# A change to a kernel

A Trainium2 kernel in Tile. Each change is traced through the code before it is run; then its result is given, and at the end why.

## The inputs

From the reference program:

~~~python
D_MODEL = 1024
BATCH = 1
SEQ = 1024
DEPTH = 1
DEC_BATCH = 8
DEC_SEQ = 4
PAST_LEN = 4096
PAGE_SIZE = 128
HEAD_DIM = 64
A_HEADS = 8
A_KV_HEADS = 2
A_WINDOW = 128
B_GROUPS = ((128, 1), (512, 4), (2048, 16))
B_HEADS_PER_GROUP = 4
B_HEADS = 3 * B_HEADS_PER_GROUP
D_FF = 4 * D_MODEL
CONV_W = 3
BLOCK = 128
RMS_EPS = 1e-6
NEG_INF = -1e30
QA = A_HEADS * HEAD_DIM
KVA = A_KV_HEADS * HEAD_DIM
QB = B_HEADS * HEAD_DIM
B_OUT = B_HEADS_PER_GROUP * HEAD_DIM
IN_SPLITS = (QA, KVA, KVA, QB, QB, QB, D_MODEL, D_MODEL)
IN_COLS = QA + 2 * KVA + 3 * QB + 2 * D_MODEL
kernel_name = "hybrid_swa_sink_dilated_convffn_step"
F32 = jnp.float32
_drawn_inputs = setup_inputs
def setup_inputs(seed: int = 0) -> dict:
    key = jax.random.key(seed)
    ks = jax.random.split(key, 24)
    nrm = lambda k, shape, scale: jax.random.normal(k, shape, F32) * scale
    bh = B_HEADS_PER_GROUP
    return {
        "x_prompt": nrm(ks[0], (BATCH, SEQ, D_MODEL), 1.0),
        "x_sample": nrm(ks[1], (DEC_BATCH, DEC_SEQ, D_MODEL), 1.0),
        "cache_a_kv": nrm(ks[2], (DEPTH, DEC_BATCH, min(A_WINDOW, PAST_LEN), 2, A_KV_HEADS, HEAD_DIM), 1.0),
        "cache_b1_kv": nrm(ks[3], (DEPTH, DEC_BATCH, min(B_GROUPS[0][0], PAST_LEN), 2, bh, HEAD_DIM), 1.0),
        "cache_b2_kv": nrm(ks[4], (DEPTH, DEC_BATCH, min(B_GROUPS[1][0], PAST_LEN), 2, bh, HEAD_DIM), 1.0),
        "cache_b3_kv": nrm(ks[5], (DEPTH, DEC_BATCH, min(B_GROUPS[2][0], PAST_LEN), 2, bh, HEAD_DIM), 1.0),
        "state_conv": nrm(ks[6], (DEPTH, DEC_BATCH, CONV_W - 1, D_FF), 1.0),
        "w_in": nrm(ks[7], (DEPTH, D_MODEL, IN_COLS), D_MODEL ** -0.5),
        "sinks_a": nrm(ks[8], (DEPTH, A_HEADS), 0.5),
        "w_branch_a": nrm(ks[9], (DEPTH, QA, D_MODEL), QA ** -0.5),
        "w_branch_b": nrm(ks[10], (DEPTH, B_OUT, D_MODEL), B_OUT ** -0.5),
        "w_out": nrm(ks[11], (DEPTH, D_MODEL, D_MODEL), D_MODEL ** -0.5),
        "norm_mix_pre": 1.0 + nrm(ks[12], (DEPTH, D_MODEL), 0.05),
        "norm_mix_post": 1.0 + nrm(ks[13], (DEPTH, D_MODEL), 0.05),
        "norm_ffn_pre": 1.0 + nrm(ks[14], (DEPTH, D_MODEL), 0.05),
        "norm_ffn_post": 1.0 + nrm(ks[15], (DEPTH, D_MODEL), 0.05),
        "w_up": nrm(ks[16], (DEPTH, D_MODEL, 2 * D_FF), D_MODEL ** -0.5),
        "conv_w": nrm(ks[17], (DEPTH, CONV_W, D_FF), CONV_W ** -0.5),
        "conv_b": nrm(ks[18], (DEPTH, D_FF), 0.02),
        "w_down": nrm(ks[19], (DEPTH, D_FF, D_MODEL), D_FF ** -0.5),
    }
def setup_inputs(seed=0):
    import zlib
    import numpy as np
    out = dict(_drawn_inputs(seed))
    spreads = {}
    factors = {'conv_b': 4.753}
    for name, (base, spread) in spreads.items():
        noise = np.random.default_rng([zlib.crc32(name.encode()), seed]).standard_normal(out[name].shape)
        drawn = base * np.exp(spread * noise) if base else spread * noise
        out[name] = __import__('jax').numpy.asarray(drawn.astype(out[name].dtype))
    for name, factor in factors.items():
        out[name] = (out[name] * factor).astype(out[name].dtype)
    return out
~~~

## The kernel

This version passes the check below. Parts that the changes do not touch are left out, as marked.

~~~python
from collections import deque
from contextlib import ExitStack
import numpy as np
import concourse.bass as bass
import concourse.tile as tile
from concourse import mybir
from concourse._compat import with_exitstack
F32 = mybir.dt.float32
F32R = mybir.dt.float32r
AF = mybir.ActivationFunctionType
OP = mybir.AluOpType
AX = mybir.AxisListType
PSUM = bass.MemoryType.PSUM
D = 1024
SEQ = 1024
NS = 32
T = SEQ + NS
CH = 352
NCH = 3
KT = D // 128
FT = 32
BIG = 1e30
EPS = 1e-6
GROUPS = ((128, 1), (512, 4), (2048, 16))
def natural(t, g, pos):
    if g < 2:
        return t[:, pos:pos + 128]
    if g == 2:
        r, i = divmod(pos, 256)
        return t[:, 0:SEQ].rearrange("p (i r) -> p r i", r=4)[:, r, i:i + 128]
    s = pos // 64
    return t[:, 0:SEQ].rearrange("p (j s) -> p s j", s=16)[:, s:s + 2, :]
def split(t, g, pos):
    return t.rearrange("p (s j) -> p s j", s=2) if g == 3 else t
@with_exitstack
def trunk(ctx, tc, a):
    nc = tc.nc
    pe, act, dve, pool, sp = nc.tensor, nc.scalar, nc.vector, nc.gpsimd, nc.sync
    ctx.enter_context(tc.manual_schedule())
    const = ctx.enter_context(tc.tile_pool(name="const", bufs=1))
    wpool = ctx.enter_context(tc.tile_pool(name="wpool", bufs=1))
    cpool = ctx.enter_context(tc.tile_pool(name="cpool", bufs=1))
    tpool = ctx.enter_context(tc.tile_pool(name="tpool", bufs=1))
    spool = ctx.enter_context(tc.tile_pool(name="spool", bufs=1))
    psum = ctx.enter_context(tc.tile_pool(name="psum", bufs=8, space=PSUM))
    dram = ctx.enter_context(tc.tile_pool(name="dram", bufs=1, space=bass.MemoryType.DRAM))
    def T_(name, dt=F32, n=T):
        return tpool.tile([128, n], dt, name=name, tag="T", bufs=17, padded_shape=[128, 1074])
    def bank(name="bank", dt=F32):
        return psum.tile([128, 512], dt, name=name, tag="bank")
    def C_(name):
        return cpool.tile([128, KT, CH], F32R, name=name, tag="C", bufs=6)
    ident = const.tile([128, 128], F32, name="ident")
    gfp = const.tile([128, KT], F32, name="gfp")
    small = {}
    def tiny(name, n=1, bufs=4):
        return spool.tile([128, n], F32, name=name, tag=f"tiny_{name}", bufs=bufs, padded_shape=[128, max(n, 3)])
    def as32(ap):
        return ap.bitcast(F32)
    def w_load(src, n=1024):
        raw = wpool.tile([128, n], F32, name="raw", tag="raw", bufs=2, padded_shape=[128, 1024])
        sp.dma_start(raw, src)
        return raw
    def w_split(raw, tiles=None, eng=None):
        n = raw.shape[1]
        if tiles is None:
            h = wpool.tile([128, n], F32R, name="wh", tag="W", bufs=6, padded_shape=[128, 1024])
            l = wpool.tile([128, n], F32R, name="wl", tag="W", bufs=6, padded_shape=[128, 1024])
        else:
            h, l = tiles
        act.copy(h, raw)
        (eng or pool).tensor_tensor(l, raw, as32(h), op=OP.subtract)
        return h, l
    class Stream:
        def __init__(self, units, eng):
            self.units, self.eng = units, eng
            self.raw, self.hl = {}, {}
        def load(self, i):
            if i < len(self.units) and i not in self.raw:
                src, n, mk = self.units[i]
                self.raw[i] = w_load(src, n)
        def cut(self, i, eng=None):
            if i < len(self.units) and i not in self.hl:
                self.load(i)
                mk = self.units[i][2]
                self.hl[i] = w_split(self.raw[i], mk() if mk else None, eng or self.eng)
                self.load(i + 1)
                self.load(i + 2)
        def get(self, i):
            self.cut(i)
            return self.hl[i]
    def rstd_of(ssq, rows):
        n = ssq.shape[1]
        v, s, r, t = (tiny(x, n, 2) for x in "vsrt")
        p = slice(rows[0], rows[1])
        dve.tensor_scalar(v[p], ssq[p], 1.0 / D, EPS, op0=OP.mult, op1=OP.add)
        act.activation(s[p], v[p], AF.Sqrt)
        dve.reciprocal(r[p], s[p])
        dve.tensor_tensor(t[p], r[p], r[p], op=OP.mult)
        dve.tensor_tensor(t[p], t[p], v[p], op=OP.mult)
        dve.tensor_scalar(t[p], t[p], -0.5, 1.5, op0=OP.mult, op1=OP.add)
        dve.tensor_tensor(r[p], r[p], t[p], op=OP.mult)
        return r
    def row(name):
        g = T_("row_" + name, n=D)
        src = a[name]
        sp.dma_start(g, bass.AP(tensor=src.tensor, offset=src.offset, ap=[[0, 128], [1, D]]))
        return g
    def to_features(xn, rows, hh, hl, c0):
        r0, r1 = rows
        n = r1 - r0
        for half in range(2):
            p = bank("tr")
            pv = p.rearrange("p (k t) -> p k t", k=4)
            for k in range(4):
                kk = 4 * half + k
                pe.transpose(pv[:, k, :n], xn[r0:r1, kk * 128:(kk + 1) * 128], ident[r0:r1, r0:r1])
            oh = hh[:, 4 * half:4 * half + 4, c0:c0 + n]
            ol = hl[:, 4 * half:4 * half + 4, c0:c0 + n]
            act.copy(oh, pv[:, :, :n])
            dve.tensor_tensor(ol, pv[:, :, :n], as32(oh), op=OP.subtract)
    hT = [(C_("hh"), C_("hl")) for _ in range(NCH)]
    xs = {}
    def load_x(c):
        for i in range(3):
            n = 96 if i == 2 else 128
            t0 = c * CH + i * 128
            x = xs[c, i] = T_("x", n=D)
            sp.dma_start(x[:n], a["x"][t0:t0 + n])
    ssqs = {}
    def first_square(c, i):
        n = 96 if i == 2 else 128
        if i == 0:
            ssqs[c] = tiny("ssq", 3, 2)
            dve.memset(ssqs[c], 1.0)
        scr = T_("scr", n=D)
        act.activation(scr[:n], xs[c, i][:n], AF.Square, accum_out=ssqs[c][:n, i:i + 1])
        if i == 2:
            ssqs[c] = rstd_of(ssqs[c], (0, 128))
    def first_scale(c, i, gain):
        n = 96 if i == 2 else 128
        x = xs[c, i]
        dve.scalar_tensor_tensor(x[:n], x[:n], ssqs[c][:n, i:i + 1], gain[:n], op0=OP.mult, op1=OP.mult)
    def first_turn(c, i):
        n = 96 if i == 2 else 128
        to_features(xs.pop((c, i)), (0, n), *hT[c], i * 128)
    def product(ps, terms, mid=None, late=False):
        mm = []
        for wh, wl, xh, xl in terms:
            mm += [(wh, xh), (wl, xh), (wh, xl)]
        if late:
            mm = mm[0::3] + mm[1::3] + mm[2::3]
        for i, (w, x) in enumerate(mm):
            if mid is not None and i == len(mm) // 2:
                mid()
            pe.matmul(ps, lhsT=w, rhs=x, start=(i == 0), stop=(i == len(mm) - 1))
    def unit_terms(hl, xh, xl, nk=KT, k0=0):
        h, l = (t.rearrange("p (k c) -> p k c", c=128) for t in hl)
        return [(h[:, k0 + k], l[:, k0 + k], xh[:, k], xl[:, k]) for k in range(nk)]
    p1 = ExitStack()
    w1 = p1.enter_context(tc.tile_pool(name="w1", bufs=1))
    cfgs = [("a", 0, 0)] + [("b", g, hp) for g in (3, 2, 1) for hp in range(2)]
    order = []
    for kind, g, hp in cfgs:
        if kind == "a":
            order += [(5, "v", kind, g, hp), (4, "k", kind, g, hp)] + [(j, "q", kind, 0, j) for j in range(4)]
        else:
            o = (g - 1) * 2 + hp
            order += [(18 + o, "v", kind, g, hp), (12 + o, "k", kind, g, hp), (6 + o, "q", kind, g, hp)]
    units = [(a["w_in"][ct], 1024, None) for ct, *_ in order]
    tab_order = [(kind, g, hp) for _, what, kind, g, hp in order if what == "q"]
    ab_of = {}
    seq2 = []
    def add2(kind, j):
        seq2.append((kind, j))
        units.append((a["w_in"][24 + j] if kind == "ga" else a["w_in"][32 + j], 1024, None)
                     if kind != "y" else (a["w_ab"][j], 768, None))
    for j in (0, 1):
        add2("ga", j)
        add2("gb", j)
    for x in (("y", 0), ("ga", 2), ("y", 1), ("gb", 2), ("ga", 3), ("gb", 3)):
        add2(*x)
    for j in range(2, KT):
        add2("y", j)
        if j + 3 < KT:
            add2("ga", j + 2)
            add2("gb", j + 2)
    add2("ga", KT - 1)
    add2("gb", KT - 1)
    ws = Stream(units, dve)
    nsink = const.tile([128, 8], F32, name="nsink")
    psink = const.tile([128, 8], F32, name="psink")
    sink_s = const.tile([128, 4], F32, name="sink_s")
    sk = a["sinks"]
    def load_sinks():
        sp.dma_start(psink, bass.AP(tensor=sk.tensor, offset=sk.offset, ap=[[0, 128], [1, 8]]))
        for i in range(2):
            for h in range(4):
                sp.dma_start(sink_s[32 * h:32 * h + 32, i:i + 1],
                             bass.AP(tensor=sk.tensor, offset=sk.offset + 4 * i + h, ap=[[0, 32], [1, 1]]))
        dve.tensor_scalar(nsink, psink, -1.0, None, op0=OP.mult)
        dve.tensor_scalar(sink_s[:, 2:4], sink_s[:, 0:2], -1.0, None, op0=OP.mult)
    qkv_s = dram.tile([48, NS, 64], F32, name="qkv_s")
    o_a = [None] * 4
    run = [None, None]
    def perm_cols(dst, g, c):
        n = CH if c < 2 else CH - NS
        t0 = c * CH
        if g < 2:
            return dst[:, t0:t0 + n], (lambda s: s[:, 0:n])
        d = 4 if g == 2 else 16
        v = dst[:, 0:SEQ].rearrange("p (r i) -> p r i", r=d)[:, :, t0 // d:(t0 + n) // d]
        return v, (lambda s: s[:, 0:n].rearrange("p (i r) -> p r i", r=d))
    flip = [0]
    def evac(dst, src, scale=None, eng=None):
        flip[0] = (flip[0] + 1) % 3
        if eng == "act" or (eng is None and flip[0]):
            act.activation(dst, src, AF.Copy, scale=1.0 if scale is None else scale)
        elif scale is None:
            dve.tensor_copy(dst, src)
        else:
            dve.tensor_scalar(dst, src, scale, None, op0=OP.mult)
    def store_prompt(t, g, hp, kv):
        if g == 0:
            sp.dma_start(a["p_a"][kv], t[:, 896:1024])
        elif g == 1:
            sp.dma_start(a["p_1"][hp, kv], t[:, 896:1024])
        elif g == 2:
            sp.dma_start(a["p_2"][hp, kv].rearrange("p (r i) -> p r i", r=4),
                           t[:, 0:SEQ].rearrange("p (r i) -> p r i", r=4)[:, :, 128:256])
        else:
            sp.dma_start(a["p_3"][hp, kv], t[:, 0:SEQ])
    def store_sample(ct, kind, what, g, hp, st):
        p = bank("trs")
        pe.transpose(p[:NS, :128], st, ident)
        r = w1.tile([NS, 128], F32, name="srow", tag="srow", bufs=1)
        act.copy(r, p[:NS, :128])
        act.dma_start(qkv_s[2 * ct:2 * ct + 2].rearrange("h t d -> t h d"), r.rearrange("t (h d) -> t h d", h=2))
        if what != "q":
            o = a[("s_a", "s_1", "s_2", "s_3")[g]]
            win = o.shape[1]
            kv = 0 if what == "k" else 1
            act.dma_start(o[:, win - 4:win, kv, hp * 128:(hp + 1) * 128], r)
    def v_tokens(vT):
        vt = T_("vtok", n=SEQ)
        for half in range(2):
            p = bank("trv")
            for i in range(4):
                o = (4 * half + i) * 128
                pe.transpose(p[:, i * 128:(i + 1) * 128], vT[:, o:o + 128], ident)
            evac(vt[:, half * 512:(half + 1) * 512], p)
        return vt
# ... lines 253 to 255 left out
    def slot(g, i):
        return (i % 2) * 4 + i // 2 if g == 2 else i
    def stat_ap(t, g, s=0):
        if g == 3:
            return bass.AP(tensor=t.tensor, offset=t.offset + 4 * s, ap=[[64, 64], [8, 8], [1, 4]])
        ap = [[16, 128], [2048, 2], [1, 16]] if g == 2 else [[4, 128], [512, 8], [1, 4]]
        return bass.AP(tensor=t.tensor, offset=t.offset, ap=ap)
    def store_stat(g, hp, t):
        d = stats[g, hp] = dram.tile([SEQ, 4], F32, name=f"stat{g}{hp}")
        if g == 3:
            for s in range(2):
                sp.dma_start(stat_ap(d, 3, s), t[64 * s:64 * s + 64])
        else:
            sp.dma_start(stat_ap(d, 2), t.rearrange("p (e r) x -> p e (r x)", e=2))
    def load_stat(g, hp):
        if g == 3:
            return
        d = stats[g + 1, hp]
        t = past[hp] = w1.tile([128, 8, 4], F32, name="past", tag="past", bufs=2)
        sp.dma_start(t.rearrange("p (e r) x -> p e (r x)", e=2) if g == 2 else t, stat_ap(d, g))
    def attention(n, kind, g, hp, q, k, vt):
# ... lines 277 to 296 left out
        if kind == "b":
            had = past.pop(hp, None)
            if g > 1:
                out = w1.tile([128, 8, 4], F32, name="stat", tag="stat", bufs=2)
        def scores(i):
            s = st[i] = dict(kb=blocks[i])
            nk = 128 * len(blocks[i])
            S = [bank("S") for _ in range(2)]
# ... lines 305 to 310 left out
            P = s["P"] = w1.tile([128, 2, nk], F32, name="P", tag="P", bufs=3, padded_shape=[128, 2, 256])
# ... lines 312 to 333 left out
        def scale(i):
# ... lines 335 to 343 left out
            if old is not None:
# ... lines 345 to 353 left out
                wb = s["wb"] = w1.tile([128, 2, 64], F32, name="wb", tag="wb", bufs=2)
# ... lines 355 to 357 left out
        def turn(i):
            s = st[i]
            m = len(s["kb"])
            PT = bank("PT")
            for h in range(2):
                for j in range(m):
                    o = (h * m + j) * 128
                    pe.transpose(PT[:, o:o + 128], s["P"][:, h, j * 128:(j + 1) * 128], ident)
            yield 0.22 * m
            n = 256 * m
            PTs = s["PTs"] = w1.tile([128, n], F32, name="PTs", tag="PTs", bufs=2, padded_shape=[128, 512])
            act.copy(PTs, PT[:, :n])
        def values(i):
            s = st[i]
            m = len(s["kb"])
            O = s["O"] = bank("O")
# ... lines 374 to 396 left out
    flying = []
    waiting = deque()
    RANK = (2, 0, 1, 3)
    def attention_step():
        cost = 0.0
        if not waiting and nexts:
            waiting.extend(attention(*nexts.popleft()))
        if waiting:
            i, stages = waiting.popleft()
            flying.append([i, stages, 0])
        parts = []
# ... lines 408 to 414 left out
        for _, p in sorted(parts, key=lambda z: z[0]):
# ... lines 416 to 420 left out
    def load_tab(n):
        if n < len(tab_order) and n not in tabs:
            kind, g, hp = tab_order[n]
            tabs[n] = tab = w1.tile([128, 2, 256], F32, name="tab", tag="tab", bufs=2)
            w = 128 if g == 3 else 256
            ti = hp if kind == "a" else 4 + (g - 1) * 2 + hp
            sp.dma_start(tab[:, :, :w], a["tab_p"][ti, :, :, :w])
    SO = {}
    def sample_group(si, cts, g):
        KC = 8
        qs = w1.tile([128, 64], F32, name="qs", tag="qs", bufs=2)
        kn = w1.tile([128, 2, 4, 64], F32, name="kn", tag="kn", bufs=1)
        base, d0 = qkv_s.tensor, qkv_s.offset
        HS = NS * 64
        sp.dma_start(qs, bass.AP(tensor=base, offset=d0 + cts[0][0] * HS, ap=[[cts[0][1] * HS, 4], [64, NS], [1, 64]]))
# ... lines 436 to 444 left out
        tab = w1.tile([128, 132], F32, name="stab", tag="stab", bufs=1)
        sp.dma_start(tab, a["tab_s"][si])
        S = w1.tile([128, 132], F32, name="sS", tag="sS", bufs=1)
        NC = 128 // KC
        tiles = {}
        def load(x, i):
            t = w1.tile([128, KC, 64], F32, name="kv", tag="kv", bufs=6)
            sp.dma_start(t, a["kv_s"][si, x, :, i * KC:(i + 1) * KC])
            tiles[x, i] = t
        for i in range(4):
            load(0, i)
        for _ in range(5):
# ... lines 457 to 481 left out
        o = const.tile([128, 64], F32, name=f"so{si}", tag=f"so{si}")
# ... lines 483 to 486 left out
        def gather(t):
            part = w1.tile([128, 64], F32, name="part", tag="part", bufs=2)
            dve.tensor_reduce(part, t.rearrange("p k d -> p d k"), axis=AX.X, op=OP.add)
            dve.tensor_tensor(o, o, part, op=OP.add)
# ... lines 491 to 502 left out
    sa = const.tile([128, 2, 64], F32, name="sa")
    sb = const.tile([128, 2, 64], F32, name="sb")
    def cut_tile(src, name, n=T):
        h, l = T_(name + "h", F32R), T_(name + "l", F32R)
        act.copy(h[:, 0:n], src[:, 0:n])
        dve.tensor_tensor(l[:, 0:n], src[:, 0:n], as32(h[:, 0:n]), op=OP.subtract)
        return h, l
# ... lines 510 to 569 left out
    copies = deque(copies)
    def copy_rows():
        if copies:
            o, s = copies.popleft()
            sp.dma_start(o, s)
# ... lines 575 to 577 left out
    OA, OB = [], []
    credit = [0.0, 0.0]
    def beat(us, ratio=1.0, ratio2=1.4):
        credit[0] = min(credit[0] + us * ratio, us)
        if credit[0] > 0 and (flying or waiting or nexts):
            credit[0] -= attention_step()
        elif ends and not (flying or waiting or nexts):
            ends.popleft()()
        credit[1] = min(credit[1] + us * ratio2, 2 * us)
        while aux2 and credit[1] > 0:
            try:
                credit[1] -= next(aux2[0])
            except StopIteration:
                aux2.popleft()
# ... lines 592 to 595 left out
    g0 = row("g_mix_pre")
    sp.dma_start(ident, a["ident"])
    ws.load(0)
    ws.load(1)
    load_x(1)
    for i in range(3):
        first_square(0, i)
    pool.tensor_tensor(xs[0, 1], xs[0, 1], g0, op=OP.mult)
    ws.cut(0, pool)
    first_scale(0, 0, g0)
    first_scale(0, 2, g0)
# ... lines 607 to 609 left out
    first_turn(0, 2)
    ws.cut(1, pool)
    for i in range(3):
        first_square(1, i)
    load_x(2)
    norms = deque()
    for x in range(12):
        norms.append([])
        c, y = divmod(x, 6)
        if y < 2:
            norms[-1] += [lambda c=c, i=i: first_scale(c + 1, i, g0) for i in ((0, 1), (2,))[y]]
# ... lines 621 to 626 left out
    DT = 12 * 0.1495
    def finish_unit(ct, what, kind, g, hp, dst, stt):
        h_ = 0 if kind == "a" else hp
        store_sample(ct, kind, what, g, h_, stt)
        if what != "q":
            store_prompt(dst, g, h_, 0 if what == "k" else 1)
# ... lines 633 to 636 left out
        else:
            nexts.append((hp if kind == "a" else 10 - 2 * g + hp, kind, g, hp, dst, kvq["k"], kvq["v"]))
            if kind == "a" and hp == 3:
                for i in range(2):
                    aux2.append(sample_group(i, ((i, 2), (8 + i, 0), (10 + i, 0)), 0))
                aux2.append(sample_a())
            elif kind == "b" and hp == 1:
                o = 4 * (g - 1)
                aux2.append(sample_group(1 + g, ((12 + o, 1), (24 + o, 1), (36 + o, 1)), g))
                if g == 1:
                    aux2.append(sample_b())
    later = deque()
    def next_norm():
        for step in norms.popleft() if norms else ():
            step()
    sched = [(u, c) for c in range(NCH) for u in range(3)]
    sched += [(u, c) for u in range(3, len(order)) for c in range(NCH)]
    live = {}
    for n, (u, c) in enumerate(sched):
        ct, what, kind, g, hp = order[u]
        hl = ws.get(u)
        if c == 0:
            live[u] = (T_(what + "T", n=SEQ), w1.tile([128, NS], F32, name="stt", tag="stt", bufs=3))
        dst, stt = live[u]
        ps = bank("dense")
        pc = ps[:, 0:CH]
        product(pc, unit_terms(hl, *hT[c]), (lambda: beat(DT)) if n > 5 else next_norm, n < 6 and u == 0)
        d, sh = perm_cols(dst, g, c)
        sc = -0.125 if what == "q" else None
        evac(d, sh(pc), sc)
        if c == 2:
            evac(stt, pc[:, CH - NS:CH], sc)
        if n < 6:
            next_norm()
        if n == 0:
            ws.cut(2, pool)
        if n == 7 or (n >= 9 and c == 0):
            ws.cut(3 if n == 7 else u + 1)
            if u >= 3:
                ws.cut(u + 2)
        while later:
            later.popleft()()
        beat(DT)
        if n % 6 == 5:
            copy_rows()
        if c == 2:
            later.append(lambda z=(ct, what, kind, g, hp, dst, stt): finish_unit(*z))
    u0 = len(order)
    sig = {}
    mixed = None
    mpool = None
    def end_branch(hp):
        OB.append(cut_tile(run[hp], "ob", SEQ))
        run[hp] = None
    ends += [lambda: end_branch(0), lambda: end_branch(1)]
    raw_sig = deque()
    def end_sig():
        k = raw_sig.popleft()
        act.activation(sig[k], sig[k], AF.Sigmoid)
    wo = {}
    def wo_next():
        if len(wo) < KT:
            k = (len(wo) + 3) % KT
            tl = (T_("woh", F32R, D), T_("wol", F32R, D)) if k > 2 else None
            wo[k] = w_split(w_load(a["w_out"][k]), tl, dve)
    visits = [(n, range(NCH)) for n in range(len(seq2))]
    i = seq2.index(("y", 0))
    assert seq2[i:i + 3] == [("y", 0), ("ga", 2), ("y", 1)]
    visits[i:i + 3] = [(i, (0, 1)), (i + 1, range(NCH)), (i + 2, (0, 1)), (i, (2,)), (i + 2, (2,))]
    fed = u0 + 1
    for n, cols in visits:
        kind, j = seq2[n]
        hl = ws.get(u0 + n)
        while later:
            later.popleft()()
        if kind == "y" and j < 2:
            while flying or waiting or nexts or ends or (2 in cols and aux2):
                beat(1.0)
            while raw_sig:
                end_sig()
            if j:
                due.append(True)
            if j == 0 and 2 in cols:
                p1.close()
                mpool = ctx.enter_context(tc.tile_pool(name="mpool", bufs=1))
                mixed = mpool.tile([128, KT, T], F32, name="mixed", tag="M")
        if kind != "y":
            sig[kind, j] = T_("sig")
        for c in cols:
            cs = slice(c * CH, (c + 1) * CH)
            if kind != "y":
                ps = bank("dense")[:, 0:CH]
                product(ps, unit_terms(hl, *hT[c]), lambda: beat(DT, ratio2=1.75))
                if c == 0:
                    raw = bool(flying or waiting or nexts)
                act.activation(sig[kind, j][:, cs], ps, AF.Copy if raw else AF.Sigmoid)
                if raw and c == 2:
                    raw_sig.append((kind, j))
                beat(DT, ratio2=1.75)
                if raw_sig and not (flying or waiting or nexts):
                    end_sig()
                if (kind, j, c) == ("ga", 2, 1):
                    due.append(True)
            else:
                h, l = (t.rearrange("p (k c) -> p k c", c=128) for t in hl)
                pa = bank("dense")[:, 0:CH]
                product(pa, [(h[:, k], l[:, k], OA[k][0][:, cs], OA[k][1][:, cs]) for k in range(4)])
                beat(DT, ratio2=1.75)
                pb = bank("dense")[:, 0:CH]
                product(pb, [(h[:, 4 + k], l[:, 4 + k], OB[k][0][:, cs], OB[k][1][:, cs]) for k in range(2)])
                beat(DT / 2, ratio2=1.75)
                if j == KT - 1:
                    m = mixed[:, j, cs]
                    if c == 0:
                        y7 = T_("y7")
                    act.copy(m, pa)
                    act.copy(y7[:, cs], pb)
                else:
                    sga, sgb = sig["ga", j][:, cs], sig["gb", j][:, cs]
                    dve.tensor_tensor(sga, pa, sga, op=OP.mult)
                    dve.tensor_tensor(sgb, pb, sgb, op=OP.mult)
                    if mixed is not None:
                        cs = slice(0 if len(cols) == 1 else c * CH, (c + 1) * CH)
                        pool.tensor_tensor(mixed[:, j, cs], sig["ga", j][:, cs], sig["gb", j][:, cs], op=OP.add)
            if kind == "gb" and j == KT - 1:
                m = mixed[:, j, cs]
                dve.tensor_tensor(m, m, sig["ga", j][:, cs], op=OP.mult)
                dve.tensor_tensor(y7[:, cs], y7[:, cs], sig["gb", j][:, cs], op=OP.mult)
                dve.tensor_tensor(m, m, y7[:, cs], op=OP.add)
            if c == cols[0] and (kind, j) != ("ga", 2) and (j, cols) != (0, (2,)):
                fed += 1
                ws.cut(fed)
            if n >= len(seq2) - 2:
                wo_next()
                if c == 1:
                    wo_next()
        if n % 2:
            copy_rows()
    x2d = dram.tile([T, D], F32, name="x2d")
    while len(wo) < KT:
        wo_next()
    gpost = row("g_mix_post")
    gpre = row("g_ffn_pre")
    h2 = []
    def token_tile(i):
        c, s = divmod(i, 3)
        return c * CH + (0, 128, 224)[s], (32 if s == 2 else 0)
    def cut_mixed(i):
        t0, _ = token_tile(i)
        h, l = T_("mh", F32R, D), T_("ml", F32R, D)
        h, l = (t.rearrange("p (k t) -> p k t", k=KT) for t in (h, l))
        src = mixed[:, :, t0:t0 + 128]
        act.copy(h, src)
        (pool if i else dve).tensor_tensor(l, src, as32(h), op=OP.subtract)
        return h, l
    def post(i, ps, x):
        t0, r0 = token_tile(i)
        c, s = divmod(i, 3)
        p = slice(r0, 128)
        sq = tiny("sq", 6, 2)
        junk = bank("junk")
        for half in range(2):
            act.activation(junk, ps[half], AF.Square, accum_out=sq[:, half:half + 1])
        ssq = tiny("ssq", 1, 2)
        dve.tensor_tensor(ssq, sq[:, 0:1], sq[:, 1:2], op=OP.add)
        r = rstd_of(ssq, (0, 128))
        for half in range(2):
            hs = slice(512 * half, 512 * half + 512)
            dve.scalar_tensor_tensor(ps[half], ps[half], r, gpost[:, hs], op0=OP.mult, op1=OP.mult)
        for half in range(2):
            hs = slice(512 * half, 512 * half + 512)
            dve.tensor_tensor(x[:, hs], x[:, hs], ps[half], op=OP.add)
        sp.dma_start(x2d[t0 + r0:t0 + 128], x[p])
        sq2 = tiny("sq", 6, 2)
        for half in range(2):
            act.activation(junk, x[:, 512 * half:512 * half + 512], AF.Square, accum_out=sq2[:, half:half + 1])
        ssq2 = tiny("ssq", 1, 2)
        dve.tensor_tensor(ssq2, sq2[:, 0:1], sq2[:, 1:2], op=OP.add)
        r2 = rstd_of(ssq2, (0, 128))
        dve.scalar_tensor_tensor(x, x, r2, gpre, op0=OP.mult, op1=OP.mult)
        yield
        if s == 0:
            h2.append((C_("h2h"), C_("h2l")))
        hh, hl = h2[c]
        c0 = s * 128
        n = 128 - r0
        qs = []
        for half in range(2):
            q = bank("tr3")
            qs.append(q.rearrange("p (k t) -> p k t", k=4))
            for k in range(4):
                kk = 4 * half + k
                pe.transpose(qs[half][:, k], x[:, kk * 128:(kk + 1) * 128], ident)
        for half in range(2):
            ks = slice(4 * half, 4 * half + 4)
            act.copy(hh[:, ks, c0:c0 + n], qs[half][:, :, r0:])
        for half in range(2):
            ks = slice(4 * half, 4 * half + 4)
            dve.tensor_tensor(hl[:, ks, c0:c0 + n], qs[half][:, :, r0:], as32(hh[:, ks, c0:c0 + n]), op=OP.subtract)
        yield
    up_units = []
    for f in range(FT):
        up_units.append((a["w_up"][f], 1024, None))
        up_units.append((a["w_up"][FT + f], 1024, None))
        up_units.append((a["w_down"][f], 1024, lambda: (T_("wdh", F32R, D), T_("wdl", F32R, D))))
    us = Stream(up_units, pool)
    mhl = cut_mixed(0)
    pend = deque()
    for i in range(9):
        t0, r0 = token_tile(i)
        x = T_("x3", n=D) if i % 3 == 2 else wpool.tile([128, D], F32, name="x3", tag="raw", bufs=2)
        sp.dma_start(x, a["x"][t0:t0 + 128])
        mh, ml = mhl
        if i + 1 < 9:
            mhl = cut_mixed(i + 1)
        ps = [bank("dense") for _ in range(2)]
        for n in range(KT):
            k = (n + 3) % KT if i == 0 else n
            h, l = wo[k]
            mm = [(mh, h, 0), (mh, h, 1), (mh, l, 0), (mh, l, 1), (ml, h, 0), (ml, h, 1)]
            for m, (s, w, half) in enumerate(mm):
                pe.matmul(ps[half], lhsT=s[:, k], rhs=w[:, 512 * half:512 * half + 512],
                          start=(n == 0 and m < 2), stop=(n == KT - 1 and m >= 4))
            if n == 4 and len(pend) > 1:
                next(pend.popleft())
        if i == 8:
            us.load(0)
            us.cut(0)
        pend.append(post(i, ps, x))
        next(pend[-1])
        copy_rows()
    cws = T_("cws", n=FT * 20)
    cw = cws[:, 0:FT * 4].rearrange("p (f x) -> p f x", x=4)
    sp.dma_start(cw, a["conv"])
    stc = cws[:, FT * 4:FT * 20].rearrange("p (f x) -> p f x", x=16)
    sp.dma_start(stc, a["state"])
    sp.dma_start(gfp, a["g_ffn_post"])
    ncv = T_("ncv", n=FT * 18).rearrange("p (f x) -> p f x", x=18)
    acc = mpool.tile([128, KT, T], F32, name="acc", tag="M")
    uhl = {}
    def down(f, ct, c):
        cs = slice(c * CH, (c + 1) * CH)
        uh, ul = uhl[f]
        wh, wl = us.hl[3 * f + 2]
        ws_ = slice(ct * 128, (ct + 1) * 128)
        ps = bank("dense")[:, 0:CH]
        product(ps, [(wh[:, ws_], wl[:, ws_], uh[:, cs], ul[:, cs])])
        if f == 0:
            act.copy(acc[:, ct, cs], ps)
        else:
            dve.tensor_tensor(acc[:, ct, cs], ps, acc[:, ct, cs], op=OP.add)
    todo = deque()
    for f in range(FT):
        at, cv = T_("a", n=1074), T_("cv", n=1072)
        us_ = T_("u")
        fr = at[:, 1026:1074].rearrange("p (b s) -> p b s", s=6)
        pool.memset(at[:, 0:2], 0.0)
        pool.tensor_copy(fr[:, :, 0:2], stc[:, f].rearrange("p (b s) -> p b s", s=2))
        for part in range(2):
            hl = us.get(3 * f + part)
            for c in range(NCH):
                cs = slice(c * CH, (c + 1) * CH)
                n = CH if c < 2 else CH - NS
                if pend and (f, part, c) in ((0, 0, 1), (0, 0, 2)):
                    next(pend.popleft())
                ps = bank("dense")[:, 0:CH]
                product(ps, unit_terms(hl, *h2[c]))
                if part == 0:
                    act.copy(at[:, 2 + c * CH:2 + c * CH + n], ps[:, :n])
                    if c == 2:
                        act.copy(fr[:, :, 2:6], ps[:, n:].rearrange("p (b s) -> p b s", s=4))
                        w = [cw[:, f, x:x + 1] for x in range(4)]
                        dve.tensor_scalar(cv, at[:, 0:1072], w[0], w[3], op0=OP.mult, op1=OP.add)
                        dve.scalar_tensor_tensor(cv, at[:, 1:1073], w[1], cv, op0=OP.mult, op1=OP.add)
                        dve.scalar_tensor_tensor(cv, at[:, 2:1074], w[2], cv, op0=OP.mult, op1=OP.add)
                        act.activation(cv, cv, AF.Gelu_apprx_tanh)
                        pool.tensor_copy(ncv[:, f, 0:2], at[:, 1024:1026])
                        pool.tensor_copy(ncv[:, f, 2:18].rearrange("p (b s) -> p b s", s=2), fr[:, :, 4:6])
                else:
                    dve.tensor_tensor(us_[:, c * CH:c * CH + n], ps[:, :n], cv[:, c * CH:c * CH + n], op=OP.mult)
                    if c == 2:
                        gs = cv[:, 1026:1072]
                        gs = bass.AP(tensor=gs.tensor, offset=gs.offset, ap=[list(gs.ap[0]), [6, 8], [1, 4]])
                        dve.tensor_tensor(us_[:, SEQ:T].rearrange("p (b s) -> p b s", s=4),
                                          ps[:, n:].rearrange("p (b s) -> p b s", s=4), gs, op=OP.mult)
                for _ in range(4):
                    if todo:
                        down(*todo.popleft())
                nxt = {(0, 0): 1, (0, 1): 2, (1, 0): 3}.get((part, c))
                if nxt:
                    us.cut(3 * f + nxt)
        uh, ul = T_("uh", F32R), T_("ul", F32R)
        act.copy(uh, us_)
        dve.tensor_tensor(ul, us_, as32(uh), op=OP.subtract)
        uhl[f] = (uh, ul)
        if f < FT - 2:
            todo += [(f, ct, c) for ct in range(KT) for c in range(NCH)]
        if f % 2:
            copy_rows()
        if f == FT - 2:
            sp.dma_start(a["ncv"][:, :f], ncv[:, :f])
    sp.dma_start(a["ncv"][:, FT - 2:], ncv[:, FT - 2:])
    while copies:
        copy_rows()
    ones = tiny("ones", 1, 1)
    dve.memset(ones, 1.0)
    xs4 = {}
    def load4(i):
        t0, r0 = token_tile(i)
        xs4[i] = T_("x4", n=D)
        sp.dma_start(xs4[i], x2d[t0:t0 + 128])
    def final(c, sqs):
        ss = bank("ss")
        for s in range(3):
            t0 = (0, 128, 224)[s]
            for n, sq in enumerate(sqs):
                pe.matmul(ss[:, s:s + 1], lhsT=sq[:, t0:t0 + 128], rhs=ones, start=(n == 0), stop=(n == len(sqs) - 1))
        r = rstd_of(ss[:, 0:3], (0, 128))
        yield
        for s in range(3):
            t0, r0 = token_tile(3 * c + s)
            x = xs4.pop(3 * c + s)
            for half in range(2):
                p = bank("fin")
                for k in range(4):
                    pe.transpose(p[:, k * 128:(k + 1) * 128], acc[:, 4 * half + k, t0:t0 + 128], ident)
                hs = slice(512 * half, 512 * half + 512)
                dve.scalar_tensor_tensor(x[:, hs], p, r[:, s:s + 1], x[:, hs], op0=OP.mult, op1=OP.add)
            sp.dma_start(a["y"][t0 + r0:t0 + 128], x[r0:])
            yield
    for i in range(3):
        load4(i)
    step = iter(())
    for c in range(NCH):
        cs = slice(c * CH, (c + 1) * CH)
        sqs = []
        for ct in range(KT):
            ws_ = slice(ct * 128, (ct + 1) * 128)
            ps = bank("dense")[:, 0:CH]
            product(ps, [(us.hl[3 * f + 2][0][:, ws_], us.hl[3 * f + 2][1][:, ws_], uhl[f][0][:, cs], uhl[f][1][:, cs])
                         for f in (FT - 2, FT - 1)])
            m = acc[:, ct, cs]
            dve.tensor_tensor(m, ps, m, op=OP.add)
            sq = wpool.tile([128, CH], F32, name="sq", tag="W", bufs=6, padded_shape=[128, 1024])
            act.activation(sq, m, AF.Square)
            act.activation(m, m, AF.Copy, scale=gfp[:, ct:ct + 1])
            if ct == 0 or ct == KT - 1:
                sqs.append(sq)
            else:
                pool.tensor_tensor(sqs[0], sqs[0], sq, op=OP.add)
            if ct in (2, 4, 5, 6):
                next(step, None)
        step = final(c, sqs)
        if c < NCH - 1:
            for i in range(3):
                load4(3 * c + 3 + i)
    for _ in step:
        pass
def _tables():
# ... lines 996 to 1003 left out
    def put(valid, d, slope):
        return np.where(valid, slope * d.astype(np.float32), big).astype(np.float32)
# ... lines 1006 to 1037 left out
def _layout(inp):
    f = {k: np.asarray(v) for k, v in inp.items()}
    cc = np.ascontiguousarray
    d = {}
    d["x"] = np.concatenate([f["x_prompt"].reshape(SEQ, D), f["x_sample"].reshape(NS, D)], axis=0)
    pair = [h for j in range(4) for h in (j, j + 4)]
    cols = np.concatenate([np.arange(64) + 64 * h for h in pair])
    w = f["w_in"][0]
    w = np.concatenate([w[:, cols], w[:, 512:]], axis=1)
    def units(m):
        kt = m.shape[0] // 128
        return cc(m.reshape(kt, 128, -1, 128).transpose(2, 1, 0, 3)).reshape(-1, 128, kt * 128)
    d["w_in"] = units(w)
    d["w_ab"] = units(np.concatenate([f["w_branch_a"][0][cols], f["w_branch_b"][0]], axis=0))
    d["w_out"] = f["w_out"][0].reshape(KT, 128, D)
    d["w_up"] = units(f["w_up"][0])
    d["w_down"] = f["w_down"][0].reshape(FT, 128, D)
    d["g_mix_pre"] = f["norm_mix_pre"][0]
    d["g_mix_post"] = f["norm_mix_post"][0]
    d["g_ffn_pre"] = f["norm_ffn_pre"][0]
    d["g_ffn_post"] = cc(f["norm_ffn_post"][0].reshape(KT, 128).T)
    d["sinks"] = f["sinks_a"][0]
    conv = np.concatenate([f["conv_w"][0], f["conv_b"]], axis=0)
# ... lines 1061 to 1079 left out
_OUTS = {
    "y": (T, D), "p_a": (2, 128, 128), "p_1": (2, 2, 128, 128), "p_2": (2, 2, 128, 512), "p_3": (2, 2, 128, 1024),
    "s_a": (8, 128, 2, 128), "s_1": (8, 128, 2, 256), "s_2": (8, 512, 2, 256), "s_3": (8, 2048, 2, 256),
    "ncv": (128, FT, 18),
}
def build(nc, d):
    a = {}
    for n, v in d.items():
        a[n] = nc.dram_tensor(f"in_{n}", v.shape, mybir.dt.from_np(v.dtype), kind="ExternalInput").ap()
    for n, s in _OUTS.items():
        a[n] = nc.dram_tensor(f"out_{n}", s, F32, kind="ExternalOutput").ap()
    with tile.TileContext(nc) as tc:
        trunk(tc, a)
# ... lines 1093 to 1112 left out
def kernel(**inputs):
    import concourse.bacc as _bacc
    from concourse.bass_utils import run_bass_kernel_spmd as _run
    d = _layout(inputs)
    nc = _bacc.Bacc("TRN2", target_bir_lowering=False, num_devices=1)
    build(nc, d)
    r = _run(nc, [{f"in_{n}": v for n, v in d.items()}], core_ids=[0])
    return _returned({n: r.results[0][f"out_{n}"] for n in _OUTS})
~~~

## The check

Each version is built for the chip and then run in the instruction-level simulator with its race detector on. The run must end, and the outputs must be finite and agree with the reference within bounds. A version can fail by a data race, a semaphore race, a deadlock, NaN or inf, wrong values, a read of memory that it has not written, or a refusal by the build. The simulator fills memory that was never written with NaN and refuses most reads of bytes that still belong to an earlier tile. Tile gives a tile its slot at its first write; tiles of one tag take their slots in the order in which the code first writes them, while other ready work may be reordered; a deadlock over slots is found when the kernel is built. The race detector takes semaphore waits and drains, with what follows from them, as order. Queue order serves between TensorE's matmuls and transposes, except in the row-tile case below; on another engine it does not order a compute instruction's write after an earlier compute instruction's read, whatever the distance. It also counts as data races, when nothing orders them, two engines on one PSUM bank and 32-partition quadrant, reads included; two matmuls from different row tiles of one tiling mode into one bank and quadrant; and two Pool instructions in which different Q7 cores both read or both write the same 16 partitions, the cores being counted from each operand's start partition. A wait on an engine's compute instruction covers its earlier compute instructions. Most reads of SBUF or PSUM bytes last written under another tensor's name are refused, padding included.

## Change 1, to the kernel above

~~~diff
--- before.py
+++ after.py
@@ -79,13 +79,14 @@
             if i < len(self.units) and i not in self.raw:
                 src, n, mk = self.units[i]
                 self.raw[i] = w_load(src, n)
-        def cut(self, i, eng=None):
+        def cut(self, i, eng=None, ahead=True):
             if i < len(self.units) and i not in self.hl:
                 self.load(i)
                 mk = self.units[i][2]
                 self.hl[i] = w_split(self.raw[i], mk() if mk else None, eng or self.eng)
-                self.load(i + 1)
-                self.load(i + 2)
+                if ahead:
+                    self.load(i + 1)
+                    self.load(i + 2)
         def get(self, i):
             self.cut(i)
             return self.hl[i]
@@ -699,6 +700,17 @@
             k = (len(wo) + 3) % KT
             tl = (T_("woh", F32R, D), T_("wol", F32R, D)) if k > 2 else None
             wo[k] = w_split(w_load(a["w_out"][k]), tl, dve)
+    def token_tile(i):
+        c, s = divmod(i, 3)
+        return c * CH + (0, 128, 224)[s], (32 if s == 2 else 0)
+    def cut_mixed(i):
+        t0, _ = token_tile(i)
+        h, l = T_("mh", F32R, D), T_("ml", F32R, D)
+        h, l = (t.rearrange("p (k t) -> p k t", k=KT) for t in (h, l))
+        src = mixed[:, :, t0:t0 + 128]
+        act.copy(h, src)
+        pool.tensor_tensor(l, src, as32(h), op=OP.subtract)
+        return h, l
     visits = [(n, range(NCH)) for n in range(len(seq2))]
     i = seq2.index(("y", 0))
     assert seq2[i:i + 3] == [("y", 0), ("ga", 2), ("y", 1)]
@@ -766,6 +778,8 @@
             if c == cols[0] and (kind, j) != ("ga", 2) and (j, cols) != (0, (2,)):
                 fed += 1
                 ws.cut(fed)
+            if (n, c) == (len(seq2) - 1, 1):
+                mhl = cut_mixed(0)
             if n >= len(seq2) - 2:
                 wo_next()
                 if c == 1:
@@ -778,17 +792,6 @@
     gpost = row("g_mix_post")
     gpre = row("g_ffn_pre")
     h2 = []
-    def token_tile(i):
-        c, s = divmod(i, 3)
-        return c * CH + (0, 128, 224)[s], (32 if s == 2 else 0)
-    def cut_mixed(i):
-        t0, _ = token_tile(i)
-        h, l = T_("mh", F32R, D), T_("ml", F32R, D)
-        h, l = (t.rearrange("p (k t) -> p k t", k=KT) for t in (h, l))
-        src = mixed[:, :, t0:t0 + 128]
-        act.copy(h, src)
-        (pool if i else dve).tensor_tensor(l, src, as32(h), op=OP.subtract)
-        return h, l
     def post(i, ps, x):
         t0, r0 = token_tile(i)
         c, s = divmod(i, 3)
@@ -806,7 +809,7 @@
         for half in range(2):
             hs = slice(512 * half, 512 * half + 512)
             dve.tensor_tensor(x[:, hs], x[:, hs], ps[half], op=OP.add)
-        sp.dma_start(x2d[t0 + r0:t0 + 128], x[p])
+        (act if i == 8 else sp).dma_start(x2d[t0 + r0:t0 + 128], x[p])
         sq2 = tiny("sq", 6, 2)
         for half in range(2):
             act.activation(junk, x[:, 512 * half:512 * half + 512], AF.Square, accum_out=sq2[:, half:half + 1])
@@ -840,12 +843,15 @@
         up_units.append((a["w_up"][FT + f], 1024, None))
         up_units.append((a["w_down"][f], 1024, lambda: (T_("wdh", F32R, D), T_("wdl", F32R, D))))
     us = Stream(up_units, pool)
-    mhl = cut_mixed(0)
     pend = deque()
+    def load3(i):
+        t0, _ = token_tile(i)
+        x = T_("x3", n=D) if i % 3 == 2 else wpool.tile([128, D], F32, name="x3", tag="raw", bufs=2)
+        sp.dma_start(x, a["x"][t0:t0 + 128])
+        return x
     for i in range(9):
         t0, r0 = token_tile(i)
-        x = T_("x3", n=D) if i % 3 == 2 else wpool.tile([128, D], F32, name="x3", tag="raw", bufs=2)
-        sp.dma_start(x, a["x"][t0:t0 + 128])
+        x = x8 if i == 8 else load3(i)
         mh, ml = mhl
         if i + 1 < 9:
             mhl = cut_mixed(i + 1)
@@ -857,14 +863,21 @@
             for m, (s, w, half) in enumerate(mm):
                 pe.matmul(ps[half], lhsT=s[:, k], rhs=w[:, 512 * half:512 * half + 512],
                           start=(n == 0 and m < 2), stop=(n == KT - 1 and m >= 4))
-            if n == 4 and len(pend) > 1:
-                next(pend.popleft())
-        if i == 8:
-            us.load(0)
-            us.cut(0)
+            if n == 4:
+                if i == 8:
+                    us.cut(0, None, False)
+                    us.load(1)
+                if len(pend) > 1:
+                    next(pend.popleft())
+        if i == 7:
+            x8 = load3(8)
+            us.raw[0] = T_("raw", n=D)
+            sp.dma_start(us.raw[0], us.units[0][0])
         pend.append(post(i, ps, x))
         next(pend[-1])
-        copy_rows()
+        if i < 7:
+            copy_rows()
+    us.load(2)
     cws = T_("cws", n=FT * 20)
     cw = cws[:, 0:FT * 4].rearrange("p (f x) -> p f x", x=4)
     sp.dma_start(cw, a["conv"])
@@ -885,6 +898,14 @@
             act.copy(acc[:, ct, cs], ps)
         else:
             dve.tensor_tensor(acc[:, ct, cs], ps, acc[:, ct, cs], op=OP.add)
+    def gate(cv, us_, c, ps):
+        n = CH if c < 2 else CH - NS
+        dve.tensor_tensor(us_[:, c * CH:c * CH + n], ps[:, :n], cv[:, c * CH:c * CH + n], op=OP.mult)
+        if c == 2:
+            gs = cv[:, 1026:1072]
+            gs = bass.AP(tensor=gs.tensor, offset=gs.offset, ap=[list(gs.ap[0]), [6, 8], [1, 4]])
+            dve.tensor_tensor(us_[:, SEQ:T].rearrange("p (b s) -> p b s", s=4),
+                              ps[:, n:].rearrange("p (b s) -> p b s", s=4), gs, op=OP.mult)
     todo = deque()
     for f in range(FT):
         at, cv = T_("a", n=1074), T_("cv", n=1072)
@@ -892,39 +913,40 @@
         fr = at[:, 1026:1074].rearrange("p (b s) -> p b s", s=6)
         pool.memset(at[:, 0:2], 0.0)
         pool.tensor_copy(fr[:, :, 0:2], stc[:, f].rearrange("p (b s) -> p b s", s=2))
-        for part in range(2):
+        held, ready = deque(), False
+        turns = [(p, c) for p in range(2) for c in range(NCH)]
+        if f == 0:
+            turns[2:4] = turns[3], turns[2]
+        for part, c in turns:
             hl = us.get(3 * f + part)
-            for c in range(NCH):
-                cs = slice(c * CH, (c + 1) * CH)
-                n = CH if c < 2 else CH - NS
-                if pend and (f, part, c) in ((0, 0, 1), (0, 0, 2)):
-                    next(pend.popleft())
-                ps = bank("dense")[:, 0:CH]
-                product(ps, unit_terms(hl, *h2[c]))
-                if part == 0:
-                    act.copy(at[:, 2 + c * CH:2 + c * CH + n], ps[:, :n])
-                    if c == 2:
-                        act.copy(fr[:, :, 2:6], ps[:, n:].rearrange("p (b s) -> p b s", s=4))
-                        w = [cw[:, f, x:x + 1] for x in range(4)]
-                        dve.tensor_scalar(cv, at[:, 0:1072], w[0], w[3], op0=OP.mult, op1=OP.add)
-                        dve.scalar_tensor_tensor(cv, at[:, 1:1073], w[1], cv, op0=OP.mult, op1=OP.add)
-                        dve.scalar_tensor_tensor(cv, at[:, 2:1074], w[2], cv, op0=OP.mult, op1=OP.add)
-                        act.activation(cv, cv, AF.Gelu_apprx_tanh)
-                        pool.tensor_copy(ncv[:, f, 0:2], at[:, 1024:1026])
-                        pool.tensor_copy(ncv[:, f, 2:18].rearrange("p (b s) -> p b s", s=2), fr[:, :, 4:6])
-                else:
-                    dve.tensor_tensor(us_[:, c * CH:c * CH + n], ps[:, :n], cv[:, c * CH:c * CH + n], op=OP.mult)
-                    if c == 2:
-                        gs = cv[:, 1026:1072]
-                        gs = bass.AP(tensor=gs.tensor, offset=gs.offset, ap=[list(gs.ap[0]), [6, 8], [1, 4]])
-                        dve.tensor_tensor(us_[:, SEQ:T].rearrange("p (b s) -> p b s", s=4),
-                                          ps[:, n:].rearrange("p (b s) -> p b s", s=4), gs, op=OP.mult)
-                for _ in range(4):
-                    if todo:
-                        down(*todo.popleft())
-                nxt = {(0, 0): 1, (0, 1): 2, (1, 0): 3}.get((part, c))
-                if nxt:
-                    us.cut(3 * f + nxt)
+            cs = slice(c * CH, (c + 1) * CH)
+            n = CH if c < 2 else CH - NS
+            if pend and (f, part, c) in ((0, 0, 1), (0, 0, 2)):
+                next(pend.popleft())
+            ps = bank("dense")[:, 0:CH]
+            product(ps, unit_terms(hl, *h2[c]))
+            ready = ready or (part, c) == (0, 2)
+            if part == 0:
+                act.copy(at[:, 2 + c * CH:2 + c * CH + n], ps[:, :n])
+                if c == 2:
+                    act.copy(fr[:, :, 2:6], ps[:, n:].rearrange("p (b s) -> p b s", s=4))
+                    w = [cw[:, f, x:x + 1] for x in range(4)]
+                    dve.tensor_scalar(cv, at[:, 0:1072], w[0], w[3], op0=OP.mult, op1=OP.add)
+                    dve.scalar_tensor_tensor(cv, at[:, 1:1073], w[1], cv, op0=OP.mult, op1=OP.add)
+                    dve.scalar_tensor_tensor(cv, at[:, 2:1074], w[2], cv, op0=OP.mult, op1=OP.add)
+                    act.activation(cv, cv, AF.Gelu_apprx_tanh)
+                    pool.tensor_copy(ncv[:, f, 0:2], at[:, 1024:1026])
+                    pool.tensor_copy(ncv[:, f, 2:18].rearrange("p (b s) -> p b s", s=2), fr[:, :, 4:6])
+            else:
+                held.append((c, ps))
+            while held and ready:
+                gate(cv, us_, *held.popleft())
+            for _ in range(4):
+                if todo:
+                    down(*todo.popleft())
+            nxt = {(0, 0): 1, (0, 1): 2, (1, 0): 3}.get((part, c))
+            if nxt:
+                us.cut(3 * f + nxt)
         uh, ul = T_("uh", F32R), T_("ul", F32R)
         act.copy(uh, us_)
         dve.tensor_tensor(ul, us_, as32(uh), op=OP.subtract)
@@ -980,7 +1002,7 @@
             sq = wpool.tile([128, CH], F32, name="sq", tag="W", bufs=6, padded_shape=[128, 1024])
             act.activation(sq, m, AF.Square)
             act.activation(m, m, AF.Copy, scale=gfp[:, ct:ct + 1])
-            if ct == 0 or ct == KT - 1:
+            if ct == 0 or ct >= KT - 1:
                 sqs.append(sq)
             else:
                 pool.tensor_tensor(sqs[0], sqs[0], sq, op=OP.add)
~~~

### Trace

1. Hunks in order.
 - `Stream.cut` gains `ahead`, which gates the `load(i + 1)` and `load(i + 2)` calls (tag raw, 2 slots).
 - `token_tile` and `cut_mixed` move above the visits. The subtract is now always on `pool`; tile 0 used `dve` before.
 - `cut_mixed(0)` is called in the last visit at c == 1 (two T slots earlier than before).
 - `post(8)` stores to `x2d` from `act`.
 - `load3` is new. At i == 7, x8 and `us.raw[0]` are loaded into T tiles. At i == 8, n == 4, unit 0 is cut and unit 1 loaded. Unit 2 is loaded after the loop. `copy_rows` runs only for i < 7.
 - `gate`, `held`, `ready` and `turns` reorder f = 0 and keep a PSUM bank longer.
 - `ct == KT - 1` becomes `ct >= KT - 1`.

2. Does `cut_mixed(0)` read finished data? It reads `mixed[:, :, 0:128]`. Row k = 7 is made in the last visit (gb, 7) by `dve.tensor_tensor(m, m, y7[:, cs], op=OP.add)`; c = 0 covers columns 0..351, and the call follows c = 1. Rows 2..6 come from the `pool` adds of their y visits. Rows 0 and 1 are written whole in their `(2,)` pass, where `cs` starts at 0 and ends at 1056. All 128 columns are written under the name `mixed` before the read. Tile supplies the DVE→ACT and Pool→ACT waits.

3. Is the Pool subtract legal? `l`, `src` and `as32(h)` are SBUF tiles on all 128 partitions, so each Q7 core stays on its own 16 partitions. The Trainium skill's GPSIMD page warns that a Pool instruction reading partitions written by another core is unsafe without a wait. Here operands start at partition 0 on both sides, and Tile adds waits as well. Closed.

4. T slots at the moved cut (17). Visits end y7, ga7, gb7. Calls of `wo_next` in ga7: 1 + 2 + 1 = 4 (k = 3..6); in gb7 c = 0: k = 7. That makes 10 T tiles, all written before mh. With y7, sig ga7 and sig gb7 the count is 13; mh and ml make 15; gpost and gpre make 17. OA and OB were last read by the y7 products, before these. The next pair, `cut_mixed(1)`, needs two releases: y7 and both sigs end with c = 2 of gb7, earlier in the code. Nothing waits on something behind it.

5. T slots in the token loop. Permanent: 10 wo + 2 rows = 12. Two mh/ml pairs make 16, and one x3 (i = 2 or 5) makes 17. x3 of i = 5 is popped at i = 7, n == 4: pend is [5, 6] there. At the end of i = 7, x8 takes x5's slot or one from mh7/ml7, whose matmuls are all issued. `us.raw[0]` takes another: 12 + mh8, ml8 + x8 + raw0 = 16 once pair 7 ends. The two DMAs wait only on PE work already issued, and the `x2d` store of `post(7)` behind them on sp is not needed by that PE work.

6. `us.cut(0, None, False)` at i = 8, n == 4. `load(0)` returns since 0 is in `raw`. The width is `raw.shape[1]` = 1024, matching W tiles. W has 6 slots, held by wo[0], wo[1], wo[2]. At i = 8, `k` is `n`, so their last matmuls are n = 0, 1, 2, issued already. wh and wl take wo[0]'s pair. raw0 was written whole by `sp.dma_start(us.raw[0], us.units[0][0])` under its own name.

7. `us.load(1)` is traced before `next(pend.popleft())` for post 6. The raw tag then holds x6 and x7, so unit 1 needs x6 released, and x6's transposes are later in the code. Is there a cycle? sp waits on PE transposes of x6. These need x6 scaled by DVE (first half of `post(6)`, long issued; its store precedes on sp), banks, and no sp work behind `load(1)`. The ACT and DVE halves write C tiles; the hT pairs are finished. sp resumes. Closed.

8. `us.load(2)` needs x7's slot, and x7's transposes come at (f, part, c) = (0, 0, 1). Behind it on sp are cws, state and gfp; `at` of f = 0 follows cws in tag T. Could Pool's memset of `at` block PE? The PE needs product (0,0,0), fed by unit 0 already cut, then x7's transposes into two banks. Neither needs `at`: `act.copy(at...)` may stall, leaving one bank held. x7 is scaled in `post(7)`, traced at the end of i = 7. `post(8)`'s ACT and DVE work lies ahead of the stalled copy and frees its banks. So x7 is released, unit 2, cws and `at` follow. No cycle.

9. `(act if i == 8 else sp).dma_start`: ACT waits for the DVE add, then squares x. The DVE scaling in place must wait for this store to finish reading; Tile tracks it as a tile access. A plain DMA from ACT is legal (HWDGE in the Trainium skill's DMA page). That page also says queues do not order dependent DMAs; `load4` reads `x2d` through Tile's tracked dependence and its completion semaphore.

10. f = 0 order. `turns[2:4] = turns[3], turns[2]` gives (0,0), (0,1), (1,0), (0,2), (1,1), (1,2). pend is [7, 8]: 7 pops at (0,1), 8 at (0,2). Product (1,0) reads `h2[0]`, complete since posts 0..2; (0,1) reads `h2[1]`, complete from posts 3..5; (0,2) reads `h2[2]` after posts 6..8. Unit 1 is cut at (0,0).

11. Is `cv` written before `gate`? At (1,0) `ready` is False, so `(0, ps)` is held. At (0,2), `ready` turns True, part 0 writes `cv` through Gelu, then `gate(cv, us_, 0, ps)` runs. Gates (1,1) and (1,2) follow at once. For f = 1 and f = 31, the order is the old one, and `held` empties each turn. `gate` recomputes `n` from its own c, so c = 0 uses 352 though the loop's n is 320. All of `us_` 0..1055 is written.

12. Banks at (0,2): one held, two tr3, one dense, perhaps earlier ones awaiting ACT; the held bank is freed by DVE after Gelu, whose last input from the PE is that dense product. With 8 banks the PE can reach it.

13. Cuts in f = 0: 1, 2, 3 come in order at (0,0), (0,1), (1,0). Unit 3 takes wo[2]'s W pair; unit 4 in f = 1 needs unit 0 finished, its last use being (0,2) of f = 0. raw: unit 3 replaces raw1, unit 4 replaces raw2, unit 5 replaces raw3, each cut earlier in the code.

14. Leftovers. `ct >= KT - 1` with ct up to 7 equals the old test. Fewer `copy_rows` calls are made up by `while copies`. `acc` shares tag M with `mixed`, last read by `cut_mixed(8)` at i = 7, before any `down`.

15. No fault follows from the steps. The riskiest new access is the load of unit 1 into x6's slot ahead of x6's transposes; it closes because `next(pend.popleft())` for post 6 needs nothing behind that load on sp. The forecast is that the version passes.

Verdict before the run: it passes the check (chance of passing: 88 in 100).

### Result

The version passed the check.

## Why change 1 passed

A near version read memory that it had not written, or went out of bounds:

~~~text
RuntimeError: Attempt to read data for sbuf tensor cv_8987 (id: 1123) accessed memory that's potentially conflicting with
  - raw_8826 (line 48, id: 1088)
~~~

From that version to this one:

~~~diff
--- before.py
+++ after.py
@@ -899,4 +899,12 @@
         else:
             dve.tensor_tensor(acc[:, ct, cs], ps, acc[:, ct, cs], op=OP.add)
+    def gate(cv, us_, c, ps):
+        n = CH if c < 2 else CH - NS
+        dve.tensor_tensor(us_[:, c * CH:c * CH + n], ps[:, :n], cv[:, c * CH:c * CH + n], op=OP.mult)
+        if c == 2:
+            gs = cv[:, 1026:1072]
+            gs = bass.AP(tensor=gs.tensor, offset=gs.offset, ap=[list(gs.ap[0]), [6, 8], [1, 4]])
+            dve.tensor_tensor(us_[:, SEQ:T].rearrange("p (b s) -> p b s", s=4),
+                              ps[:, n:].rearrange("p (b s) -> p b s", s=4), gs, op=OP.mult)
     todo = deque()
     for f in range(FT):
@@ -906,4 +914,5 @@
         pool.memset(at[:, 0:2], 0.0)
         pool.tensor_copy(fr[:, :, 0:2], stc[:, f].rearrange("p (b s) -> p b s", s=2))
+        held, ready = deque(), False
         turns = [(p, c) for p in range(2) for c in range(NCH)]
         if f == 0:
@@ -917,4 +926,5 @@
             ps = bank("dense")[:, 0:CH]
             product(ps, unit_terms(hl, *h2[c]))
+            ready = ready or (part, c) == (0, 2)
             if part == 0:
                 act.copy(at[:, 2 + c * CH:2 + c * CH + n], ps[:, :n])
@@ -929,10 +939,7 @@
                     pool.tensor_copy(ncv[:, f, 2:18].rearrange("p (b s) -> p b s", s=2), fr[:, :, 4:6])
             else:
-                dve.tensor_tensor(us_[:, c * CH:c * CH + n], ps[:, :n], cv[:, c * CH:c * CH + n], op=OP.mult)
-                if c == 2:
-                    gs = cv[:, 1026:1072]
-                    gs = bass.AP(tensor=gs.tensor, offset=gs.offset, ap=[list(gs.ap[0]), [6, 8], [1, 4]])
-                    dve.tensor_tensor(us_[:, SEQ:T].rearrange("p (b s) -> p b s", s=4),
-                                      ps[:, n:].rearrange("p (b s) -> p b s", s=4), gs, op=OP.mult)
+                held.append((c, ps))
+            while held and ready:
+                gate(cv, us_, *held.popleft())
             for _ in range(4):
                 if todo:
~~~

The easiest place to break is the reordered f = 0 pass. `turns[2:4] = turns[3], turns[2]` runs (1, 0) before (0, 2), but `cv` gets its first write only at (0, 2), in `dve.tensor_scalar(cv, at[:, 0:1072], ...)`, followed by two more DVE steps and the Gelu. The multiply for (1, 0) reads `cv[:, 0:352]`.

In this version the part-1 branch only does `held.append((c, ps))`. `while held and ready` calls `gate` once `ready` is True, which `ready = ready or (part, c) == (0, 2)` sets in the turn that writes `cv`; the loop stands after that write in the code. The product stays in its PSUM bank meanwhile, and `gate` recomputes `n` from its own c, so chunk 0 keeps 352 columns.

The near version kept the swap but multiplied by `cv` directly at (1, 0). Tile gives a slot at the first write, so that read met bytes of an earlier tile. The message names `cv_8987` against `raw_8826`. The latter is likely `us.raw[0] = T_("raw", n=D)`, which shares tag T with `cv`; the message does not print the tag. The rule, refusing a read of bytes that still belong to an earlier tile, comes from the check and shows in the message.

On a chip. No chip run of this version is shown, and a pass in the simulator leaves that open.

The trace in hindsight. The forecast was right. Step 11 decided it: it asked whether `cv` is written before `gate`, and closed that with `ready` False at (1, 0) and True at (0, 2). Step 10 gives the correct turn order for it. Step 15 picks the load of unit 1 as the riskiest access; the near run shows that the `cv` read was the place where a neighbouring version broke. The pass settles the slot and bank doubts of steps 5, 7, 8 and 12 for the build and the simulator. No step rests on left-out lines.

To carry over. When turns of an unrolled loop are swapped, check for each moved read that its tile's first write still precedes it in the code; if a consumer is deferred instead, check that its flag is set in the turn that writes the tile and that loop-dependent sizes are recomputed for the deferred index.
